# A change to a kernel

A Trainium2 kernel in raw Bass. Each change is traced through the code before it is run; then its result is given, and at the end why.

## The inputs

From the reference program:

~~~python
D_MODEL = 1024
BATCH = 1
SEQ = 4096
DEPTH = 1
DEC_BATCH = 8
DEC_SEQ = 16
PAST_LEN = 1024
CHUNK = 64
SSD_WIDTH = D_MODEL // 2
SSD_HEAD_DIM = 64
SSD_HEADS = SSD_WIDTH // SSD_HEAD_DIM
SSD_GROUPS = 2
SSD_HEADS_PER_GROUP = SSD_HEADS // SSD_GROUPS
SSD_STATE = 128
CONV_WIDTH = 4
CONV_DIM = SSD_WIDTH + 2 * SSD_GROUPS * SSD_STATE
GMLP_WIDTH = D_MODEL - SSD_WIDTH
GMLP_GROUPS = 8
GMLP_GROUP_DIM = GMLP_WIDTH // GMLP_GROUPS
GMLP_CHUNK = 128
IN_PROJ = SSD_WIDTH + CONV_DIM + SSD_HEADS + 2 * GMLP_WIDTH
N_EXPERT_GROUPS = 4
EXPERTS_PER_GROUP = 8
N_EXPERTS = N_EXPERT_GROUPS * EXPERTS_PER_GROUP
TOP_K_IN_GROUP = 2
D_EXPERT = 256
MOE_BLOCK = 128
EPS = 1e-6
kernel_name = "hybrid_ssd_gmlp_hmoe_stream_step"
~~~

The reference program's inputs, by name, type and shape:

~~~text
x_prompt: float32 [1, 4096, 1024]
x_sample: float32 [8, 16, 1024]
cache_conv: float32 [1, 8, 3, 1024]
state_ssm: float32 [1, 8, 8, 64, 128]
norm1_g: float32 [1, 1024]
w_in: float32 [1, 1024, 2568]
conv_w: float32 [1, 4, 1024]
conv_b: float32 [1, 1024]
dt_bias: float32 [1, 8]
a_log: float32 [1, 8]
d_skip: float32 [1, 8]
ssm_norm_g: float32 [1, 512]
ln_v_g: float32 [1, 512]
ln_v_b: float32 [1, 512]
w_spatial: float32 [1, 8, 128, 128]
b_spatial: float32 [1, 8, 128]
w_out: float32 [1, 1024, 1024]
norm2_g: float32 [1, 1024]
w_router_group: float32 [1, 1024, 4]
b_router_group: float32 [1, 4]
w_router_expert: float32 [1, 1024, 32]
b_router_expert: float32 [1, 32]
w_gate: float32 [1, 32, 1024, 256]
w_up: float32 [1, 32, 1024, 256]
w_down: float32 [1, 32, 256, 1024]
final_norm_g: float32 [1024]
~~~

## The kernel

This version passes the check below. Parts that the changes do not touch are left out, as marked.

~~~python
from contextlib import ExitStack
import concourse.bass as bass
from concourse import mybir
F32 = mybir.dt.float32
I32 = mybir.dt.int32
U32 = mybir.dt.uint32
ALU = mybir.AluOpType
ACT = mybir.ActivationFunctionType
AX = mybir.AxisListType
P = 128
D = 1024
KD = D // P
SEQ = 4096
NP = SEQ // P
NT = NP + 1
T = NT * P
SB, SL = 8, 16
H, HD = 8, 64
G, N = 2, 128
W = H * HD
CD = W + 2 * G * N
CB = CD // P
CW = 4
INP = W + CD + H + 2 * W
COL_Z, COL_X, COL_DT, COL_GU, COL_GV = 0, W, W + CD, W + CD + H, W + CD + H + W
NG, EG = 4, 8
NE = NG * EG
DE = 256
NR = NG + NE
R_G1, R_CBIAS, R_CW = 0, KD, KD + CB
R_BSP = R_CW + CW * CB
R_SG = R_BSP + H
R_BSS = R_SG + W // P
NROW = R_BSS + H
N_ROWS = 6
N_CONST = 3 + 2 + 3 + 2 + 1
W_GROUPS = ((COL_X, 512), (COL_X + 512, 512 + H), (COL_GU, 512), (COL_GV, 512), (COL_Z, 512))
NINIT = NE * T // P // 8
NBLK = 2 * T // P + NE
EPS = 1e-6
ARTANH = (2.000000007681758, 0.6666632164140268, 0.40024595229739224, 0.27965157758356346, 0.28157778304302755)
BIG = 1e30
class Steps:
    def __init__(self, eng, sem, fence=lambda n, k: None):
        self.eng, self.sem, self.base, self.n, self.fence = eng, sem, 0, 0, fence
    def inc(self, ins):
        self.n += 1
        ins.then_inc(self.sem, 1)
    def wait(self):
        self.eng.wait_ge(self.sem, self.base + self.n)
        self.fence(self.base, 0)
    def link(self, ins):
        self.inc(ins)
        self.wait()
    def loop_begin(self, per_turn):
        self.before, self.per_turn = self.base + self.n, per_turn
    def loop_at(self, turn):
        self.base, self.n = turn * self.per_turn + self.before, 0
    def loop_end(self, turns):
        assert self.n == self.per_turn, (self.n, self.per_turn)
        self.base, self.n = self.before + turns * self.per_turn, 0
def after(eng, sem, n):
    if isinstance(n, int) and n <= 0:
        return
    eng.wait_ge(sem, n)
DVE_TURN, POOL_TURN = 100, 32
GB = 4
WSLOTS = 4
def build(nc, x_prompt, x_sample, cache_conv, state_ssm, norm1_g, w_in, conv_w, conv_b, dt_bias, a_log,
# ... lines 70 to 73 left out
    with ctx:
        def sb(name, shape, dt=F32):
            return ctx.enter_context(nc.sbuf_tensor(name, shape, dt))
        def ps(name, shape):
            return ctx.enter_context(nc.psum_tensor(name, shape, F32))
        def sem(name):
            return ctx.enter_context(nc.semaphore(name))
        x2_d = nc.dram_tensor("x2_rows", [T + P, D], F32).ap()
        h2_d = nc.dram_tensor("h2_rows", [T + P, D], F32).ap()
        slot_d = nc.dram_tensor("slot_tokens", [NE * T + P, 2], F32).ap()
        W_IN = KD * INP
        ARENA = W_IN + KD * D
        arena = sb("arena", [P, ARENA])
# ... lines 87 to 97 left out
        neg_half = sb("neg_half", [P, 2])
        tok_id = sb("tok_id", [P, 1])
        g2_b = sb("g2_b", [P, D])
        lng_b = sb("lng_b", [P, W])
        lnb_b = sb("lnb_b", [P, W])
# ... lines 103 to 111 left out
        x_res = [sb(f"x_res{u}", [P, D]) for u in range(2)]
        hT = [sb(f"hT{u}", [P, KD, P]) for u in range(2)]
        xbc = sb("xbc", [P, CD])
        xT = sb("xT", [P, CB, P + CW - 1])
# ... lines 116 to 118 left out
        gu = [sb("gu", [P, W])] * 2
# ... lines 120 to 130 left out
        h2 = sb("h2", [P, D])
# ... lines 132 to 142 left out
        sq = sb("sq", [P, 4])
        rs = sb("rs", [P, 8])
# ... lines 145 to 154 left out
        slots_f = slots[:, :].bitcast(F32)
        spare = sb("spare", [P, 4])
# ... lines 157 to 161 left out
        tok_i = sb("tok_i", [P, P], I32)
        wt = sb("wt", [P, P])
        hb2 = [gv[:, 0:DE], gv[:, DE:2 * DE]]
        PB = [ps(f"PB{u}", [P, 512]) for u in range(2)]
        TB = [ps(f"TB{u}", [P, 4, P]) for u in range(2)]
        SS = ps("SS", [P, 2, 512])
        YB = ps("YB", [P, 512])
        MB = ps("MB", [P, 512])
# ... lines 170 to 174 left out
        names = """consts w_scaled eout_a cols_full cols_out ws_full ws_out
# ... lines 176 to 184 left out
            smp_zero smp_cache_T smp_cache_out smp_ws_T smp_ws_out smp_st_T smp_st_out smp_masks smp_dec_full
            smp_dec_out smp_new stateT_full stateT_out
            tab_cols tab_rows rows_ready lists_T lists_out tables gx_T gx_out0 gx_out1 gu_full silu_out hb_ready hbT_full hbT_out
            dn_full dn_out0 dn_out1 fin_sq fin_r fin_out""".split()
        s = {n: sem(n) for n in names}
        x_loaded = [sem(f"x_loaded{u}") for u in range(2)]
        res_loaded = [sem(f"res_loaded{u}") for u in range(2)]
# ... lines 192 to 194 left out
        x2_stored, h2_stored = sem("x2_stored"), sem("h2_stored")
        convp_stored, convs_stored, ssm_stored = (sem(n) for n in ("convp_stored", "convs_stored", "ssm_stored"))
        smp_loaded = sem("smp_loaded")
        w_loaded, wd_loaded = sem("w_loaded"), sem("wd_loaded")
        lists_loaded = sem("lists_loaded")
        gathered = [sem(f"gathered{n}") for n in range(GB)]
        added = sem("added")
        fx_loaded = [sem(f"fx_loaded{r}") for r in range(4)]
        fy_stored = [sem(f"fy_stored{u}") for u in range(2)]
        gf_loaded, pool_fin, slots_set = (sem(n) for n in ("gf_loaded", "pool_fin", "slots_set"))
        dve_step, pool_step = sem("dve_step"), sem("pool_step")
        x_tiles = x_prompt.rearrange("a (t p) d -> (a t) p d", p=P)
        y_tiles = y_prompt.rearrange("a (t p) d -> (a t) p d", p=P)
        x2_tiles = x2_d.rearrange("(t p) d -> t p d", p=P)
        h2_tiles = h2_d.rearrange("(t p) d -> t p d", p=P)
        def at_tile(tiles, t):
            if isinstance(t, int):
                return tiles[t, :, :]
            return tiles[bass.ds(t, 1), :, :].rearrange("a p d -> (a p) d")
        def input_tile(t):
            if isinstance(t, int) and t == NP:
                return x_sample.rearrange("b l d -> (b l) d")
            return at_tile(x_tiles, t)
        used = [0]
        def take(n):
            used[0] += n
            assert used[0] <= ARENA, used[0]
            return arena[:, used[0] - n:used[0]]
        CMW = SB * (P + SL)
# ... lines 224 to 234 left out
        used[0] = 0
        WSLOT = KD * 2 * DE + 2 * D
        SLOT_AT = [(k + WSLOTS - 1) % WSLOTS * WSLOT for k in range(WSLOTS)]
        SLOT = [arena[:, a:a + WSLOT] for a in SLOT_AT]
        assert sample_end <= SLOT_AT[0], sample_end
        FB = 4
        x_row = [take(D) for _ in range(FB)]
        used[0] = WSLOTS * WSLOT
        gf_b = take(D)
        fin_o = [take(D) for _ in range(2)]
        fin_s = take(D)
        def half(b):
            return slice(4 * b, 4 * b + 4)
        def flat(ap):
            return ap.rearrange("p a b -> p (a b)")
        class Turn:
# ... lines 251 to 257 left out
        def over_tiles(eng, turn, steps=None, per_turn=0):
# ... lines 259 to 279 left out
        def block_of(t):
            return lambda c: t[:, c * P:(c + 1) * P]
# ... lines 282 to 404 left out
        def pe_sample_setup(pe):
            pe.wait_ge(smp_loaded, 16 * (SB + 2))
            pe.wait_ge(s["state_ready"], NP + 1)
            R = SB * (CW - 1)
# ... lines 409 to 546 left out
        def act_x2sq(act, i, j, u):
            act.wait_ge(s["x2_half"], 2 * (i + 1))
            after(act, h2_stored, 16 * i)
            after(act, s["h2T_full"], 2 * i)
            nc.scalar.activation(h2[:, :], x_res[u][:, :], ACT.Square, accum_out=sq[:, 1:2]).then_inc(s["x2sq_ready"], 1)
        def act_xsq(act, j, u):
            act.wait_ge(x_loaded[u], 16 * (j + 1))
            nc.scalar.activation(flat(hT[u][:, :, :]), x_in[u][:, :], ACT.Square, accum_out=sq[:, 0:1]).then_inc(s["xsq_ready"], 1)
        def act_xT(act, t, u):
            for b in range(2):
                act.wait_ge(s["xT_full"], 2 * t + 1 + b)
                nc.scalar.activation(hT[u][:, half(b), :], TB[b][:, :, :], ACT.Copy).then_inc(s["xT_out"], 1)
        def act_h2T(act, i):
            for b in range(2):
                act.wait_ge(s["h2T_full"], 2 * i - 1 + b)
                nc.scalar.activation(tT[:, half(b), :], TB[b][:, :, :], ACT.Copy).then_inc(s["h2T_out"], 1)
        def act_sample_setup(act):
            R = SB * (CW - 1)
# ... lines 565 to 580 left out
        def act_phase1(act):
            for u in range(2):
                if u == 1:
                    act.wait_ge(s["xr_ready"], 1)
                act_xsq(act, 0, u)
                act_xT(act, u, u)
            act.wait_ge(s["proj0"], 1)
            nc.scalar.activation(xbc[:, 0:512], PB[0][:, :], ACT.Copy).then_inc(s["xbc0_out"], 1)
            act.wait_ge(s["proj1"], 1)
            nc.scalar.activation(xbc[:, 512:], PB[1][:, :], ACT.Copy).then_inc(s["xbc1_out"], 1)
            act.wait_ge(s["proj_gu"], 1)
            nc.scalar.activation(gu[0][:, :], PB[0][:, :], ACT.Gelu_apprx_tanh).then_inc(s["gu_out"], 1)
            act.wait_ge(s["proj_gv"], 1)
            nc.scalar.activation(gv[:, :], PB[1][:, :], ACT.Gelu_apprx_tanh).then_inc(s["gv_out"], 1)
            act.wait_ge(const_loaded, 16 * N_CONST)
            nc.scalar.activation(aneg_b[:, :], alog_b, ACT.Exp).then_inc(s["eout_a"], 1)
            act.wait_ge(s["dtneg_ready"], 1)
            nc.scalar.activation(dtw[:, 2, :], dtw[:, 1, :], ACT.Exp).then_inc(s["dtexp_ready"], 1)
            act.wait_ge(s["proj_z"], 1)
            nc.scalar.activation(zz[0][:, :], PB[1][:, :], ACT.Copy).then_inc(s["z_out"], 1)
            over_tiles(act, lambda tn: act_turn(act, tn))
        V = nc.vector
        def per_head(ap):
            return ap.rearrange("p (h a) -> p h a", a=1).broadcast_to([P, H, HD])
        def heads(ap):
            return ap.rearrange("p (h d) -> p h d", h=H)
# ... lines 607 to 706 left out
        def over(mask, n):
            return mask[:, :].rearrange("p (a t) -> p a t", a=1).broadcast_to([P, n, P])
        def dve_scale_x(dve, t, u):
            dve.wait_ge(s["xr_ready"], t + 1)
            V.tensor_scalar(x_in[u][:, :], x_in[u][:, :], rs[:, 0:1], None, ALU.mult).then_inc(s["x_scaled"], 1)
# ... lines 712 to 753 left out
        def dve_slots(dve, st, i):
# ... lines 755 to 769 left out
            st.link(V.scalar_tensor_tensor(out=rt[:, 1:2], in0=k2, scalar=float(T), in1=p2, op0=ALU.mult, op1=ALU.add))
            after(dve, scattered, 32 * (i - 1))
            st.inc(V.tensor_scalar(slots[:, 0:2], rt[:, 0:2], float(NE * T), None, ALU.add))
            for k, weight in enumerate((w1, w2)):
                st.inc(V.tensor_copy(slots_f[:, 2 + 2 * k:3 + 2 * k], tok_id[:, :]))
                st.inc(V.tensor_copy(slots_f[:, 3 + 2 * k:4 + 2 * k], weight))
            st.wait()
            V.tensor_scalar(tok_id[:, :], tok_id[:, :], float(P), None, ALU.add).then_inc(s["slots_ready"], 1)
            dve.wait_ge(s["slots_ready"], i)
        def dve_sample_masks(dve, st):
# ... lines 780 to 800 left out
        def dve_phase1(dve):
            st = Steps(dve, dve_step)
            V.memset(xT[:, :, 0:CW - 1], 0.0).then_inc(s["halo_saved"], 1)
            st.inc(V.memset(carry[:, :], 0.0))
            V.memset(state[:, :], 0.0).then_inc(s["state_ready"], 1)
            dve_scale_x(dve, 0, 0)
            dve_scale_x(dve, 1, 1)
            dve.wait_ge(s["cols_full"], 1)
            V.tensor_copy(cols[:, :], MB[:, 0:NROW]).then_inc(s["cols_out"], 1)
            dve.wait_ge(s["consts"], 1)
            st.link(V.tensor_scalar(place_i, place_i, P - 1, None, ALU.bitwise_and))
            V.tensor_scalar(slot_init[:, :, 0], place_i, float(T), None, ALU.add).then_inc(slots_set, 1)
            dve.wait_ge(s["cols_out"], 1)
            for g, (c, n) in enumerate(W_GROUPS):
                dve.wait_ge(win_loaded[g], 16)
                for k in range(KD):
                    ins = V.tensor_scalar(w_in_sb[:, k, c:c + n], w_in_sb[:, k, c:c + n], cols[:, R_G1 + k:R_G1 + k + 1], None, ALU.mult)
                ins.then_inc(s["w_scaled"], 1)
            dve.wait_ge(s["eout_a"], 1)
            st.link(V.tensor_scalar(aneg_b[:, :], aneg_b[:, :], -1.0, None, ALU.mult))
            dve_dt(dve, st, 0)
            dve_v(dve, st, 0)
            dve.wait_ge(s["ws_full"], 1)
            for b in range(2):
                V.tensor_tensor(wsT[:, half(b), :], SS[:, b, :].rearrange("p (h t) -> p h t", h=4), over(tri, 4),
                                ALU.mult).then_inc(s["ws_out"], 1)
            dve.wait_ge(wout_loaded, 16)
            for k in range(W // P):
                ins = V.tensor_scalar(w_out_sb[:, k, :], w_out_sb[:, k, :], cols[:, R_SG + k:R_SG + k + 1], None, ALU.mult)
            ins.then_inc(s["w_scaled"], 1)
            over_tiles(dve, lambda tn: dve_turn(dve, st, tn), st, DVE_TURN)
            return st
        def fence(n, k):
            if not isinstance(n, int):
                nc.gpsimd.tensor_tensor(spare[:, k:k + 1], neg_half[:, 0:1], neg_half[:, 0:1], ALU.mult)
        def root(pool, st, out, in_, scale, n):
            st.link(nc.gpsimd.tensor_scalar(out, in_, scale, EPS, ALU.mult, ALU.add))
            return nc.gpsimd.tensor_tensor(out, out, neg_half[:, 0:n], ALU.pow)
# ... lines 839 to 864 left out
        def pool_v(pool, st, t):
            pool.wait_ge(s["bn_ready"], t + 1)
            fence(t, 1)
            root(pool, st, rs[:, 4:5], mv[:, 1:2], 1.0, 1).then_inc(s["vr_ready"], 1)
# ... lines 869 to 896 left out
        def pool_phase1(pool):
            g = nc.gpsimd
            st = Steps(pool, pool_step, fence)
            def select(out, in_, op, fill, base, pattern, mult):
                st.link(g.affine_select(out=out, in_=in_, compare_op=op, fill=fill, base=base, pattern=pattern,
                                        channel_multiplier=mult))
            st.inc(g.memset(neg_half[:], -0.5))
            st.inc(g.memset(ident[:], 0.0))
            st.inc(g.memset(ones[:], 1.0))
            st.inc(g.memset(row_s[:], 1.0))
            st.link(g.memset(slot_init[:], 0))
            select(ident[:], ident[:], ALU.not_equal, 1.0, 0, [[-1, P]], 1)
            select(tri[:], ones[:], ALU.is_ge, 0.0, 0, [[1, P]], -1)
            select(stri[:], ones[:], ALU.is_gt, 0.0, 0, [[1, P]], -1)
            q_of = blk_s[:].rearrange("p (q l) -> p q l", q=SB)
            select(row_s[:], row_s[:], ALU.is_ge, 0.0, 0, [[-SL, SB]], 1)
            select(row_s[:], row_s[:], ALU.is_ge, 0.0, SL - 1, [[SL, SB]], -1)
            select(q_of, ones[:].rearrange("p (q l) -> p q l", q=SB), ALU.is_ge, 0.0, 0, [[-SL, SB], [0, SL]], 1)
            select(q_of, q_of, ALU.is_ge, 0.0, SL - 1, [[SL, SB], [0, SL]], -1)
            st.link(g.tensor_tensor(tri_s[:], tri[:], blk_s[:], ALU.mult))
            st.inc(g.iota(iota_i[:, 0:NG], pattern=[[1, NG]], base=-NG, channel_multiplier=0))
            st.inc(g.iota(iota_i[:, NG:NR], pattern=[[1, NE]], base=-NE, channel_multiplier=0))
            st.inc(g.iota(place_i, pattern=[[1, NINIT]], base=0, channel_multiplier=NINIT % P))
            st.link(g.iota(iota_i[:, NR:NR + 1], pattern=[[1, 1]], base=0, channel_multiplier=1))
            st.inc(g.tensor_copy(iota_g[:], iota_i[:, 0:NG]))
            st.inc(g.tensor_copy(iota_e[:], iota_i[:, NG:NR]))
            st.inc(g.tensor_copy(tok0[:], iota_i[:, NR:NR + 1]))
            g.tensor_copy(tok_id[:], iota_i[:, NR:NR + 1]).then_inc(s["consts"], 1)
            for t in range(2):
                pool.wait_ge(s["xsq_ready"], t + 1)
                if t == 1:
                    pool.wait_ge(s["x_scaled"], 1)
                root(pool, st, rs[:, 0:1], sq[:, 0:1], 1.0 / D, 1).then_inc(s["xr_ready"], 1)
            pool_dt(pool, st, 0)
            pool_v(pool, st, 0)
            over_tiles(pool, lambda tn: pool_turn(pool, st, tn), st, POOL_TURN)
            return st
        def sp_turn(sp, tn):
# ... lines 935 to 939 left out
            if tn.prev:
                sp.wait_ge(s["h2_ready"], i)
                sp.dma_start(at_tile(x2_tiles, i - 1), x_res[v][:, :]).then_inc(x2_stored, 16)
                sp.dma_start(at_tile(h2_tiles, i - 1), h2[:, :]).then_inc(h2_stored, 16)
            if tn.end:
                sp.dma_start(at_tile(x2_tiles, NT), x_res[v][:, :]).then_inc(x2_stored, 16)
                sp.dma_start(at_tile(h2_tiles, NT), h2[:, :]).then_inc(h2_stored, 16)
            if tn.next:
                after(sp, x2_stored, 16 * i)
                sp.dma_start(x_res[v][:, :], input_tile(i + 1)).then_inc(res_loaded[v], 16)
            if isinstance(i, int) and i == NP - 1:
                sp.wait_ge(s["xbc1_out"], NP)
                sp.dma_start(conv_prompt[0, 0, :, :], xbc[P - CW + 1:, :]).then_inc(convp_stored, 16)
                sp.wait_ge(s["dt_done"], NT)
                sp.dma_start(cache_sb[0:SB * (CW - 1), :], cache_conv.rearrange("a q l c -> (a q l) c")).then_inc(smp_loaded, 16)
# ... lines 955 to 965 left out
        def store_states(sp):
            sp.wait_ge(s["smp_new"], 8)
            sp.dma_start(ssm_sample.rearrange("a q (b h) d n -> (h d) (a q) b n", b=4), st_old).then_inc(ssm_stored, 16)
            sp.wait_ge(s["stateT_out"], 1)
            sp.dma_start(ssm_prompt.rearrange("a q (b h) d n -> (h d) (a q b) n", b=4),
                         tmp[:, :].rearrange("p (b n) -> p b n", b=4)).then_inc(ssm_stored, 16)
# ... lines 972 to 974 left out
            def small(dst, src, loaded=const_loaded):
                sp.dma_start(dst, src).then_inc(loaded, 16)
                count[loaded] += 1
# ... lines 978 to 1009 left out
        TAB_SLOT, TAB_NTH, TAB_EXPERT, TAB_PEND = 0, 1, 2, 3
        hTb = xdt[:, 0:2 * P].rearrange("p (k t) -> p k t", k=2)
        silu_g = [ycat[:, 0:DE], ycat[:, DE:2 * DE]]
        YBv = YB[:, 0:2 * P].rearrange("p (k t) -> p k t", k=2)
        list_rows = h2[:, 0:2 * P]
        g_buf = [x_in[0][:, :], x_in[1][:, :], flat(xc[:, :, :]), flat(dec[:, :, :])]
        y_buf = [x_res[0][:, :], x_res[1][:, :], flat(tT[:, :, :]), flat(wsT[:, :, :])]
        SURE = 2 * T // P // 2
        PAIRS = NBLK // 2
        def entry(eng, row, at, low, high):
            return eng.value_load(tab[0:1, row, at:at + 1], min_val=low, max_val=high)
        def pairs_used(eng):
            return eng.value_load(misc[0:1, 0:1], min_val=SURE, max_val=PAIRS)
        def over_pairs(eng, step):
            used = pairs_used(eng)
            for j in range(PAIRS):
                if j < SURE:
                    step(2 * j)
                    step(2 * j + 1)
                else:
                    with eng.If(j < used):
                        step(2 * j)
                        step(2 * j + 1)
            return used
        def dve_tables(dve, st):
# ... lines 1035 to 1077 left out
            dve.wait_ge(s["tab_rows"], 1)
            V.tensor_copy(tab[0:1, :, :], MB[0:1, :].rearrange("p (a b) -> p a b", a=4)).then_inc(s["tables"], 1)
            dve.wait_ge(s["lists_T"], 1)
            V.tensor_copy(tok_i[:, :], PB[1][:, 0:P]).then_inc(s["lists_out"], 1)
            V.tensor_copy(wt[:, :], PB[1][:, P:2 * P]).then_inc(s["lists_out"], 1)
        def load_row(sp, q, r):
            sp.dma_start(x_row[r], at_tile(x2_tiles, FB * q + r)).then_inc(fx_loaded[r], 16)
        def sp_phase2(sp):
            def of(x, e):
                return x[0, e, :, :] if isinstance(e, int) else x[0, bass.ds(e, 1), :, :].rearrange("a k n -> (a k) n")
            def load_gate_up(e, slot):
                gup = SLOT[slot][:, 0:KD * 2 * DE].rearrange("p (k n) -> p k n", k=KD)
                sp.dma_start(gup[:, :, 0:DE], of(w_gate, e).rearrange("(k p) n -> p k n", p=P)).then_inc(w_loaded, 16)
                sp.dma_start(gup[:, :, DE:], of(w_up, e).rearrange("(k p) n -> p k n", p=P)).then_inc(w_loaded, 16)
            def load_down(e, slot):
                dn = SLOT[slot][:, KD * 2 * DE:].rearrange("p (k n) -> p k n", k=2)
                sp.dma_start(dn, of(w_down, e).rearrange("(k p) n -> p k n", p=P)).then_inc(w_loaded, 16)
            sp.wait_ge(s["x2_half"], 2 * NT)
            load_gate_up(0, 0)
            load_down(0, 0)
            store_states(sp)
            sp.wait_ge(s["tables"], 1)
            sp.wait_ge(ssm_stored, 32)
            experts = sp.value_load(misc[0:1, 1:2], min_val=1, max_val=NE)
            for k in range(1, NE):
                with sp.If(k < experts):
                    expert = entry(sp, TAB_EXPERT, k, 0, NE - 1)
                    sp.wait_ge(w_loaded, 48 * k)
                    if k >= WSLOTS:
                        before = entry(sp, TAB_PEND, k - WSLOTS, 1, NBLK + 1)
                        sp.wait_ge(s["gu_full"], before)
                        load_gate_up(expert, k % WSLOTS)
                        sp.wait_ge(s["dn_full"], before)
                        load_down(expert, k % WSLOTS)
                    else:
                        load_gate_up(expert, k)
                        load_down(expert, k)
            sp.dma_start(gf_b, final_norm_g.rearrange("(a n) -> a n", a=1).broadcast_to([P, D])).then_inc(gf_loaded, 16)
        def pool_phase2(pool):
            pool.wait_ge(s["rows_ready"], 1)
            pool.wait_ge(scattered, 32 * NT)
            pool.wait_ge(h2_stored, 16 * (NT + 1))
            nc.gpsimd.indirect_dma_start(out=list_rows, out_offset=None, in_=slot_d.rearrange("(r n) a -> r (n a)", n=P),
                                         in_offset=bass.IndirectOffsetOnAxis(ap=row_i[:, 0:1], axis=0)).then_inc(lists_loaded, 16)
            pool.wait_ge(s["lists_out"], 2)
            pool.wait_ge(s["tables"], 1)
            def gather(b):
                n = b % GB
                after(pool, s["gx_T"], 2 * (b - GB + 1))
                nc.gpsimd.indirect_dma_start(out=g_buf[n], out_offset=None, in_=h2_d[:, :],
                                             in_offset=bass.IndirectOffsetOnAxis(ap=tok_i[:, b:b + 1], axis=0)).then_inc(gathered[n], 16)
            def step(b):
                gather(b + 3)
                after(pool, added, 16 * b)
                for k in range(2):
                    pool.wait_ge(s[f"dn_out{k}"], b + 1)
                nc.gpsimd.indirect_dma_start(out=x2_d[:, :], in_=y_buf[b % GB], in_offset=None, compute_op=ALU.add,
                                             out_offset=bass.IndirectOffsetOnAxis(ap=tok_i[:, b:b + 1], axis=0)).then_inc(added, 16)
                if b % 2 and b // 2 >= SURE - 1:
                    pool.wait_ge(gathered[(b + 3) % GB], 16 * ((b + 3) // GB + 1))
            for n in range(3):
                gather(n)
            return over_pairs(pool, step)
        def pe_rows(pe, b):
            pe.wait_ge(gathered[b % GB], 16 * (b // GB + 1))
            for k in range(2):
                after(pe, s[f"gx_out{k}"], b)
                for c in range(4):
                    mm = nc.tensor.transpose(TB[k][:, c, :], g_buf[b % GB][:, (4 * k + c) * P:(4 * k + c + 1) * P], ident[:])
                mm.then_inc(s["gx_T"], 1)
        def pe_gate_up(pe, b):
            u = b % 2
            slot = entry(pe, TAB_SLOT, b, 0, SLOT_AT[0])
            pe.wait_ge(w_loaded, entry(pe, TAB_NTH, b, 1, NE) * 48)
            for k in range(2):
                pe.wait_ge(s[f"gx_out{k}"], b + 1)
            after(pe, s["hb_ready"], b - 1)
            for k in range(KD):
                mm = nc.tensor.matmul(PB[u][:, :], hT[u][:, k, :], arena[:, bass.ds(slot + k * 2 * DE, 2 * DE)],
                                      start=k == 0, stop=k == KD - 1)
            mm.then_inc(s["gu_full"], 1)
# ... lines 1159 to 1168 left out
        def pe_phase2(pe):
# ... lines 1170 to 1175 left out
            def step(b):
                u = b % 2
                pe_gate_up(pe, b + 1)
                slot = entry(pe, TAB_SLOT, b, 0, SLOT_AT[0])
                pe.wait_ge(s["hb_ready"], b + 1)
                after(pe, s["hbT_out"], b)
                for k in range(2):
                    mm = nc.tensor.transpose(YBv[:, k, :], hb2[u][:, k * P:(k + 1) * P], ident[:])
                mm.then_inc(s["hbT_full"], 1)
                pe_rows(pe, b + 2)
                pe.wait_ge(s["hbT_out"], b + 1)
                for n in range(2):
                    after(pe, s[f"dn_out{n}"], b)
                    for k in range(2):
                        mm = nc.tensor.matmul(SS[:, n, :], hTb[:, k, :],
                                              arena[:, bass.ds(slot + KD * 2 * DE + k * D + n * 512, 512)],
                                              start=k == 0, stop=k == 1)
                mm.then_inc(s["dn_full"], 1)
            pe_rows(pe, 0)
            pe_rows(pe, 1)
            pe_gate_up(pe, 0)
            over_pairs(pe, step)
        def act_phase2(act):
            act.wait_ge(x2_stored, 16 * (NT + 1))
            act.wait_ge(s["lists_out"], 2)
            act.wait_ge(s["tables"], 1)
            def rows0(b):
                u = b % 2
                act.wait_ge(s["gx_T"], 2 * b + 1)
                after(act, s["gu_full"], b)
                nc.scalar.activation(hT[u][:, half(0), :], TB[0][:, :, :], ACT.Copy).then_inc(s["gx_out0"], 1)
            def silu(b):
                u = b % 2
                act.wait_ge(s["gu_full"], b + 2)
                after(act, s["hb_ready"], b - 1)
                nc.scalar.activation(silu_g[u], PB[u][:, 0:DE], ACT.Silu).then_inc(s["silu_out"], 1)
            def step(b):
                act.wait_ge(s["hbT_full"], b + 1)
                after(act, s["dn_full"], b + 1)
                nc.scalar.activation(hTb, YBv, ACT.Copy).then_inc(s["hbT_out"], 1)
                silu(b + 1)
                rows0(b + 2)
                act.wait_ge(s["dn_full"], b + 2)
                after(act, added, 16 * (b - GB + 1))
                nc.scalar.activation(y_buf[b % GB][:, 0:512], SS[:, 0, :], ACT.Copy, scale=wt[:, b:b + 1]).then_inc(s["dn_out0"], 1)
            rows0(0)
            rows0(1)
            silu(0)
            return over_pairs(act, step)
        def dve_phase2(dve, st):
            def rows1(b):
                u = b % 2
                dve.wait_ge(s["gx_T"], 2 * b + 2)
                after(dve, s["gu_full"], b)
                V.tensor_copy(hT[u][:, half(1), :], TB[1][:, :, :]).then_inc(s["gx_out1"], 1)
            def gate(b):
                u = b % 2
                dve.wait_ge(s["silu_out"], b + 1)
                after(dve, s["hbT_full"], b - 1)
                V.tensor_tensor(hb2[u], silu_g[u], PB[u][:, DE:], ALU.mult).then_inc(s["hb_ready"], 1)
            def step(b):
                gate(b + 1)
                rows1(b + 2)
                dve.wait_ge(s["dn_full"], b + 2)
                after(dve, added, 16 * (b - GB + 1))
                V.tensor_scalar(y_buf[b % GB][:, 512:], SS[:, 1, :], wt[:, b:b + 1], None, ALU.mult).then_inc(s["dn_out1"], 1)
            dve.wait_ge(x2_stored, 16 * (NT + 1))
            dve.wait_ge(convs_stored, 16 * CW)
            dve.wait_ge(s["tables"], 1)
            rows1(0)
            rows1(1)
            gate(0)
            return over_pairs(dve, step)
        LAST = NP // FB
        def over_out(eng, turn):
            for r in range(FB):
                turn(0, r)
            with eng.Fori(1, LAST - 1) as q:
                for r in range(FB):
                    turn(q, r)
            for t in range(NP - FB, NT):
                turn(t // FB, t % FB)
        def whole(eng, used):
            eng.wait_ge(s["gx_T"], 4 * used + 4)
            eng.wait_ge(s["dn_full"], 2 * used + 1)
        def sp_phase3(sp):
            used = pairs_used(sp)
            sp.wait_ge(added, 32 * used)
            whole(sp, used)
            for r in range(FB):
                load_row(sp, 0, r)
            def turn(q, r):
                t = FB * q + r
                sp.wait_ge(s["fin_out"], t + 1)
                known = isinstance(t, int)
                out = y_sample.rearrange("b l d -> (b l) d") if known and t == NP else at_tile(y_tiles, t)
                sp.dma_start(out, fin_o[r % 2]).then_inc(fy_stored[r % 2], 16)
                if not known or t + FB <= NP:
                    load_row(sp, q + 1, r)
            over_out(sp, turn)
            for u in range(2):
                sp.wait_ge(fy_stored[u], 16 * (NP // 2 + 1 - u))
            for sm, n in ((convp_stored, 1), (convs_stored, CW), (ssm_stored, 2), (x2_stored, NT + 1), (h2_stored, NT + 1)):
                sp.wait_ge(sm, 16 * n)
        def pool_phase3(pool, used):
            def turn(q, r):
                t = FB * q + r
                o = r % 2
                pool.wait_ge(s["fin_sq"], t + 1)
                after(pool, s["fin_out"], t - 1)
                fence(t, 2)
                nc.gpsimd.tensor_scalar(rs[:, o:o + 1], sq[:, o:o + 1], 1.0 / D, EPS, ALU.mult, ALU.add).then_inc(pool_fin, 1)
                pool.wait_ge(pool_fin, t + 1)
                nc.gpsimd.tensor_tensor(rs[:, o:o + 1], rs[:, o:o + 1], neg_half[:, 0:1], ALU.pow).then_inc(s["fin_r"], 1)
            fence(used, 3)
            over_out(pool, turn)
        def act_phase3(act, used):
            def turn(q, r):
                t = FB * q + r
                act.wait_ge(fx_loaded[r], 16 * (q + 1))
                after(act, s["fin_r"], t - 1)
                after(act, s["fin_sq"], t)
                nc.scalar.activation(fin_s, x_row[r], ACT.Square, accum_out=sq[:, r % 2:r % 2 + 1]).then_inc(s["fin_sq"], 1)
            over_out(act, turn)
        def dve_phase3(dve, used):
            def turn(q, r):
                t = FB * q + r
                o = r % 2
                dve.wait_ge(fx_loaded[r], 16 * (q + 1))
                dve.wait_ge(s["fin_r"], t + 1)
                after(dve, fy_stored[o], 16 * (2 * q + r // 2))
                V.scalar_tensor_tensor(out=fin_o[o], in0=x_row[r], scalar=rs[:, o:o + 1], in1=gf_b,
                                       op0=ALU.mult, op1=ALU.mult).then_inc(s["fin_out"], 1)
            dve.wait_ge(gf_loaded, 16)
            over_out(dve, turn)
        block = ctx.enter_context(nc.Block())
        @block.tensor
        def _(pe):
            pe_phase1(pe)
            pe_phase2(pe)
        @block.scalar
        def _(act):
            act_phase1(act)
            act_phase3(act, act_phase2(act))
        @block.vector
        def _(dve):
            st = dve_phase1(dve)
            dve_tables(dve, st)
            dve_phase3(dve, dve_phase2(dve, st))
        @block.gpsimd
        def _(pool):
            st = pool_phase1(pool)
            pool_phase3(pool, pool_phase2(pool))
        @block.sync
        def _(sp):
            sp_phase1(sp)
            sp_phase2(sp)
            sp_phase3(sp)
_INS = ["x_prompt", "x_sample", "cache_conv", "state_ssm", "norm1_g", "w_in", "conv_w", "conv_b", "dt_bias", "a_log",
        "d_skip", "ssm_norm_g", "ln_v_g", "ln_v_b", "w_spatial", "b_spatial", "w_out", "norm2_g",
        "w_router_group", "b_router_group", "w_router_expert", "b_router_expert", "w_gate", "w_up", "w_down",
        "final_norm_g"]
_OUTS = [(1, SEQ, D), (SB, SL, D), (1, 1, CW - 1, CD), (1, 1, H, HD, N), (1, SB, CW - 1, CD), (1, SB, H, HD, N),
         (1, SB, SL, W)]
def kernel(**inputs):
# ... lines 1341 to 1345 left out
    for name in _INS:
        a = _np.ascontiguousarray(inputs[name])
        arrays[f"in_{name}"] = a
        args.append(nc.dram_tensor(f"in_{name}", a.shape, mybir.dt.from_np(a.dtype), kind="ExternalInput").ap())
    for i, shape in enumerate(_OUTS):
        args.append(nc.dram_tensor(f"out_{i}", shape, F32, kind="ExternalOutput").ap())
# ... lines 1352 to 1355 left out
~~~

## The check

Each version is built for the chip and then run in the instruction-level simulator with its race detector on. The run must end, and the outputs must be finite and agree with the reference within bounds. A version can fail by a data race, a semaphore race, a deadlock, NaN or inf, wrong values, a read of memory that it has not written, or a refusal by the build. The simulator fills memory that was never written with NaN and refuses most reads of bytes that still belong to an earlier tile.

## Change 1, to the kernel above

~~~diff
--- before.py
+++ after.py
@@ -63,7 +63,8 @@
     if isinstance(n, int) and n <= 0:
         return
     eng.wait_ge(sem, n)
-DVE_TURN, POOL_TURN = 100, 32
+LATER = 8192
+DVE_TURN, POOL_TURN = 104, 32
 GB = 4
 WSLOTS = 4
 def build(nc, x_prompt, x_sample, cache_conv, state_ssm, norm1_g, w_in, conv_w, conv_b, dt_bias, a_log,
@@ -78,8 +79,9 @@
             return ctx.enter_context(nc.psum_tensor(name, shape, F32))
         def sem(name):
             return ctx.enter_context(nc.semaphore(name))
-        x2_d = nc.dram_tensor("x2_rows", [T + P, D], F32).ap()
+        x2_d = nc.dram_tensor("x2_rows", [T, D], F32).ap()
         h2_d = nc.dram_tensor("h2_rows", [T + P, D], F32).ap()
+        first_d = nc.dram_tensor("first_rows", [T, D], F32).ap()
         slot_d = nc.dram_tensor("slot_tokens", [NE * T + P, 2], F32).ap()
         W_IN = KD * INP
         ARENA = W_IN + KD * D
@@ -185,7 +187,7 @@
             smp_zero smp_cache_T smp_cache_out smp_ws_T smp_ws_out smp_st_T smp_st_out smp_masks smp_dec_full
             smp_dec_out smp_new stateT_full stateT_out
             tab_cols tab_rows rows_ready lists_T lists_out tables gx_T gx_out0 gx_out1 gu_full silu_out hb_ready hbT_full hbT_out
-            dn_full dn_out0 dn_out1 fin_sq fin_r fin_out""".split()
+            dn_full dn_out0 dn_out1 idx_out x2_added first_added fin_mean fin_sq fin_r fin_out all_stored""".split()
         s = {n: sem(n) for n in names}
         x_loaded = [sem(f"x_loaded{u}") for u in range(2)]
         res_loaded = [sem(f"res_loaded{u}") for u in range(2)]
@@ -198,15 +200,15 @@
         w_loaded, wd_loaded = sem("w_loaded"), sem("wd_loaded")
         lists_loaded = sem("lists_loaded")
         gathered = [sem(f"gathered{n}") for n in range(GB)]
-        added = sem("added")
-        fx_loaded = [sem(f"fx_loaded{r}") for r in range(4)]
-        fy_stored = [sem(f"fy_stored{u}") for u in range(2)]
-        gf_loaded, pool_fin, slots_set = (sem(n) for n in ("gf_loaded", "pool_fin", "slots_set"))
+        first_set, first_kept = sem("first_set"), sem("first_kept")
+        first_back, x2_back, y_stored = ([sem(f"{n}{u}") for u in range(2)] for n in ("first_back", "x2_back", "y_stored"))
+        gf_loaded, slots_set = (sem(n) for n in ("gf_loaded", "slots_set"))
         dve_step, pool_step = sem("dve_step"), sem("pool_step")
         x_tiles = x_prompt.rearrange("a (t p) d -> (a t) p d", p=P)
         y_tiles = y_prompt.rearrange("a (t p) d -> (a t) p d", p=P)
         x2_tiles = x2_d.rearrange("(t p) d -> t p d", p=P)
         h2_tiles = h2_d.rearrange("(t p) d -> t p d", p=P)
+        first_tiles = first_d.rearrange("(t p) d -> t p d", p=P)
         def at_tile(tiles, t):
             if isinstance(t, int):
                 return tiles[t, :, :]
@@ -216,6 +218,8 @@
                 return x_sample.rearrange("b l d -> (b l) d")
             return at_tile(x_tiles, t)
         used = [0]
+        def flat_of(ap):
+            return ap.rearrange("p a b -> p (a b)")
         def take(n):
             used[0] += n
             assert used[0] <= ARENA, used[0]
@@ -237,12 +241,11 @@
         SLOT_AT = [(k + WSLOTS - 1) % WSLOTS * WSLOT for k in range(WSLOTS)]
         SLOT = [arena[:, a:a + WSLOT] for a in SLOT_AT]
         assert sample_end <= SLOT_AT[0], sample_end
-        FB = 4
-        x_row = [take(D) for _ in range(FB)]
         used[0] = WSLOTS * WSLOT
         gf_b = take(D)
-        fin_o = [take(D) for _ in range(2)]
-        fin_s = take(D)
+        f_buf = [take(D) for _ in range(2)]
+        m_buf = [take(D), xbc[:, :]]
+        xr_buf = [flat_of(xT[:, :, :])[:, 0:D], g2_b[:, :]]
         def half(b):
             return slice(4 * b, 4 * b + 4)
         def flat(ap):
@@ -770,9 +773,12 @@
             st.link(V.scalar_tensor_tensor(out=rt[:, 1:2], in0=k2, scalar=float(T), in1=p2, op0=ALU.mult, op1=ALU.add))
             after(dve, scattered, 32 * (i - 1))
             st.inc(V.tensor_scalar(slots[:, 0:2], rt[:, 0:2], float(NE * T), None, ALU.add))
-            for k, weight in enumerate((w1, w2)):
-                st.inc(V.tensor_copy(slots_f[:, 2 + 2 * k:3 + 2 * k], tok_id[:, :]))
+            for k, (mine, other, weight) in enumerate(((k1, k2, w1), (k2, k1, w2))):
+                st.inc(V.tensor_scalar(slots_f[:, 2 + 2 * k:3 + 2 * k], mine, other, float(LATER), ALU.is_gt, ALU.mult))
                 st.inc(V.tensor_copy(slots_f[:, 3 + 2 * k:4 + 2 * k], weight))
+            st.wait()
+            for k in range(2):
+                st.inc(V.tensor_tensor(slots_f[:, 2 + 2 * k:3 + 2 * k], slots_f[:, 2 + 2 * k:3 + 2 * k], tok_id[:, :], ALU.add))
             st.wait()
             V.tensor_scalar(tok_id[:, :], tok_id[:, :], float(P), None, ALU.add).then_inc(s["slots_ready"], 1)
             dve.wait_ge(s["slots_ready"], i)
@@ -941,8 +947,8 @@
                 sp.wait_ge(s["h2_ready"], i)
                 sp.dma_start(at_tile(x2_tiles, i - 1), x_res[v][:, :]).then_inc(x2_stored, 16)
                 sp.dma_start(at_tile(h2_tiles, i - 1), h2[:, :]).then_inc(h2_stored, 16)
+                sp.dma_start(at_tile(first_tiles, i - 1), g2_b[:, :]).then_inc(first_set, 16)
             if tn.end:
-                sp.dma_start(at_tile(x2_tiles, NT), x_res[v][:, :]).then_inc(x2_stored, 16)
                 sp.dma_start(at_tile(h2_tiles, NT), h2[:, :]).then_inc(h2_stored, 16)
             if tn.next:
                 after(sp, x2_stored, 16 * i)
@@ -1011,9 +1017,10 @@
         hTb = xdt[:, 0:2 * P].rearrange("p (k t) -> p k t", k=2)
         silu_g = [ycat[:, 0:DE], ycat[:, DE:2 * DE]]
         YBv = YB[:, 0:2 * P].rearrange("p (k t) -> p k t", k=2)
-        list_rows = h2[:, 0:2 * P]
+        list_rows = gu[0][:, 0:2 * P]
         g_buf = [x_in[0][:, :], x_in[1][:, :], flat(xc[:, :, :]), flat(dec[:, :, :])]
         y_buf = [x_res[0][:, :], x_res[1][:, :], flat(tT[:, :, :]), flat(wsT[:, :, :])]
+        first_i, last_i, smp_i = (lng_b[:, k * P:(k + 1) * P].bitcast(I32) for k in range(3))
         SURE = 2 * T // P // 2
         PAIRS = NBLK // 2
         def entry(eng, row, at, low, high):
@@ -1078,10 +1085,17 @@
             dve.wait_ge(s["tab_rows"], 1)
             V.tensor_copy(tab[0:1, :, :], MB[0:1, :].rearrange("p (a b) -> p a b", a=4)).then_inc(s["tables"], 1)
             dve.wait_ge(s["lists_T"], 1)
-            V.tensor_copy(tok_i[:, :], PB[1][:, 0:P]).then_inc(s["lists_out"], 1)
+            st.link(V.tensor_copy(first_i, PB[1][:, 0:P]))
+            V.tensor_scalar(tok_i[:, :], first_i, LATER - 1, None, ALU.bitwise_and).then_inc(s["lists_out"], 1)
             V.tensor_copy(wt[:, :], PB[1][:, P:2 * P]).then_inc(s["lists_out"], 1)
-        def load_row(sp, q, r):
-            sp.dma_start(x_row[r], at_tile(x2_tiles, FB * q + r)).then_inc(fx_loaded[r], 16)
+            early, last_f = lnb_b[:, 0:P], lnb_b[:, P:2 * P]
+            st.link(V.tensor_copy(last_f, first_i))
+            st.link(V.tensor_scalar(early, last_f, float(LATER), 2.0 * LATER, ALU.is_lt, ALU.mult))
+            st.link(V.scalar_tensor_tensor(out=last_f, in0=last_f, scalar=float(-LATER), in1=early, op0=ALU.add, op1=ALU.add))
+            st.inc(V.tensor_copy(last_i, last_f))
+            st.link(V.tensor_scalar(early, last_f, float(SEQ), 2.0 * LATER, ALU.is_lt, ALU.mult))
+            st.link(V.scalar_tensor_tensor(out=last_f, in0=last_f, scalar=float(-SEQ), in1=early, op0=ALU.add, op1=ALU.add))
+            V.tensor_copy(smp_i, last_f).then_inc(s["idx_out"], 1)
         def sp_phase2(sp):
             def of(x, e):
                 return x[0, e, :, :] if isinstance(e, int) else x[0, bass.ds(e, 1), :, :].rearrange("a k n -> (a k) n")
@@ -1093,6 +1107,7 @@
                 dn = SLOT[slot][:, KD * 2 * DE:].rearrange("p (k n) -> p k n", k=2)
                 sp.dma_start(dn, of(w_down, e).rearrange("(k p) n -> p k n", p=P)).then_inc(w_loaded, 16)
             sp.wait_ge(s["x2_half"], 2 * NT)
+            sp.dma_start(gf_b, final_norm_g.rearrange("(a n) -> a n", a=1).broadcast_to([P, D])).then_inc(gf_loaded, 16)
             load_gate_up(0, 0)
             load_down(0, 0)
             store_states(sp)
@@ -1112,32 +1127,61 @@
                     else:
                         load_gate_up(expert, k)
                         load_down(expert, k)
-            sp.dma_start(gf_b, final_norm_g.rearrange("(a n) -> a n", a=1).broadcast_to([P, D])).then_inc(gf_loaded, 16)
         def pool_phase2(pool):
             pool.wait_ge(s["rows_ready"], 1)
             pool.wait_ge(scattered, 32 * NT)
-            pool.wait_ge(h2_stored, 16 * (NT + 1))
             nc.gpsimd.indirect_dma_start(out=list_rows, out_offset=None, in_=slot_d.rearrange("(r n) a -> r (n a)", n=P),
                                          in_offset=bass.IndirectOffsetOnAxis(ap=row_i[:, 0:1], axis=0)).then_inc(lists_loaded, 16)
             pool.wait_ge(s["lists_out"], 2)
             pool.wait_ge(s["tables"], 1)
+            pool.wait_ge(h2_stored, 16 * (NT + 1))
+            def rows_of(dram, out, index, b, done, last=T - 1):
+                nc.gpsimd.indirect_dma_start(out=out, out_offset=None, in_=dram, bounds_check=last, oob_is_err=False,
+                                             in_offset=bass.IndirectOffsetOnAxis(ap=index[:, b:b + 1], axis=0)).then_inc(done, 16)
+            def rows_to(dram, src, index, b, done, last=T - 1):
+                nc.gpsimd.indirect_dma_start(out=dram, in_=src, in_offset=None, bounds_check=last, oob_is_err=False,
+                                             out_offset=bass.IndirectOffsetOnAxis(ap=index[:, b:b + 1], axis=0)).then_inc(done, 16)
             def gather(b):
                 n = b % GB
                 after(pool, s["gx_T"], 2 * (b - GB + 1))
-                nc.gpsimd.indirect_dma_start(out=g_buf[n], out_offset=None, in_=h2_d[:, :],
-                                             in_offset=bass.IndirectOffsetOnAxis(ap=tok_i[:, b:b + 1], axis=0)).then_inc(gathered[n], 16)
+                rows_of(h2_d[:, :], g_buf[n], tok_i, b, gathered[n], T + P - 1)
+            def residual(b):
+                after(pool, s["x2_added"], b - 1)
+                rows_of(x2_d[:, :], xr_buf[b % 2], last_i, b, x2_back[b % 2])
+            def earlier(b):
+                after(pool, first_kept, 16 * b)
+                after(pool, s["fin_sq"], b - 1)
+                rows_of(first_d[:, :], m_buf[b % 2], last_i, b, first_back[b % 2])
             def step(b):
-                gather(b + 3)
-                after(pool, added, 16 * b)
                 for k in range(2):
                     pool.wait_ge(s[f"dn_out{k}"], b + 1)
-                nc.gpsimd.indirect_dma_start(out=x2_d[:, :], in_=y_buf[b % GB], in_offset=None, compute_op=ALU.add,
-                                             out_offset=bass.IndirectOffsetOnAxis(ap=tok_i[:, b:b + 1], axis=0)).then_inc(added, 16)
+                rows_to(first_d[:, :], y_buf[b % GB], first_i, b, first_kept)
+                gather(b + 3)
+                residual(b + 1)
+                pool.wait_ge(s["fin_sq"], b + 1)
+                r = rs[:, b % 2:b % 2 + 1]
+                nc.gpsimd.tensor_scalar(r, sq[:, b % 2:b % 2 + 1], 1.0 / D, EPS, ALU.mult, ALU.add).then_inc(s["fin_mean"], 1)
+                pool.wait_ge(s["fin_mean"], b + 1)
+                nc.gpsimd.tensor_tensor(r, r, neg_half[:, 0:1], ALU.pow).then_inc(s["fin_r"], 1)
+                earlier(b + 1)
+                pool.wait_ge(s["fin_out"], b + 1)
+                rows_to(y_prompt.rearrange("a n d -> (a n) d"), f_buf[b % 2], last_i, b, y_stored[b % 2], SEQ - 1)
+                rows_to(y_sample.rearrange("a n d -> (a n) d"), f_buf[b % 2], smp_i, b, y_stored[b % 2], P - 1)
                 if b % 2 and b // 2 >= SURE - 1:
                     pool.wait_ge(gathered[(b + 3) % GB], 16 * ((b + 3) // GB + 1))
+                    pool.wait_ge(x2_back[0], 16 * ((b + 1) // 2 + 1))
+                    pool.wait_ge(first_back[0], 16 * ((b + 1) // 2))
             for n in range(3):
                 gather(n)
-            return over_pairs(pool, step)
+            pool.wait_ge(s["idx_out"], 1)
+            pool.wait_ge(x2_stored, 16 * NT)
+            pool.wait_ge(convs_stored, 16 * CW)
+            pool.wait_ge(first_set, 16 * NT)
+            residual(0)
+            used = over_pairs(pool, step)
+            for u in range(2):
+                pool.wait_ge(y_stored[u], 32 * used)
+            nc.gpsimd.tensor_tensor(spare[:, 3:4], neg_half[:, 0:1], neg_half[:, 0:1], ALU.mult).then_inc(s["all_stored"], 1)
         def pe_rows(pe, b):
             pe.wait_ge(gathered[b % GB], 16 * (b // GB + 1))
             for k in range(2):
@@ -1196,7 +1240,7 @@
             pe_gate_up(pe, 0)
             over_pairs(pe, step)
         def act_phase2(act):
-            act.wait_ge(x2_stored, 16 * (NT + 1))
+            act.wait_ge(x2_stored, 16 * NT)
             act.wait_ge(s["lists_out"], 2)
             act.wait_ge(s["tables"], 1)
             def rows0(b):
@@ -1216,12 +1260,15 @@
                 silu(b + 1)
                 rows0(b + 2)
                 act.wait_ge(s["dn_full"], b + 2)
-                after(act, added, 16 * (b - GB + 1))
+                after(act, first_kept, 16 * (b - GB + 1))
+                after(act, s["x2_added"], b - GB + 1)
                 nc.scalar.activation(y_buf[b % GB][:, 0:512], SS[:, 0, :], ACT.Copy, scale=wt[:, b:b + 1]).then_inc(s["dn_out0"], 1)
+                act.wait_ge(s["first_added"], b + 1)
+                nc.scalar.activation(h2[:, :], f_buf[b % 2], ACT.Square, accum_out=sq[:, b % 2:b % 2 + 1]).then_inc(s["fin_sq"], 1)
             rows0(0)
             rows0(1)
             silu(0)
-            return over_pairs(act, step)
+            over_pairs(act, step)
         def dve_phase2(dve, st):
             def rows1(b):
                 u = b % 2
@@ -1237,77 +1284,32 @@
                 gate(b + 1)
                 rows1(b + 2)
                 dve.wait_ge(s["dn_full"], b + 2)
-                after(dve, added, 16 * (b - GB + 1))
+                after(dve, first_kept, 16 * (b - GB + 1))
                 V.tensor_scalar(y_buf[b % GB][:, 512:], SS[:, 1, :], wt[:, b:b + 1], None, ALU.mult).then_inc(s["dn_out1"], 1)
-            dve.wait_ge(x2_stored, 16 * (NT + 1))
+                f = f_buf[b % 2]
+                for k in range(2):
+                    dve.wait_ge(s[f"dn_out{k}"], b + 1)
+                dve.wait_ge(x2_back[b % 2], 16 * (b // 2 + 1))
+                after(dve, y_stored[b % 2], 32 * (b // 2))
+                V.tensor_tensor(f, y_buf[b % GB], xr_buf[b % 2], ALU.add).then_inc(s["x2_added"], 1)
+                dve.wait_ge(s["x2_added"], b + 1)
+                after(dve, first_back[b % 2], 16 * ((b + 1) // 2))
+                V.tensor_tensor(f, f, m_buf[b % 2], ALU.add).then_inc(s["first_added"], 1)
+                dve.wait_ge(s["fin_r"], b + 1)
+                V.scalar_tensor_tensor(out=f, in0=f, scalar=rs[:, b % 2:b % 2 + 1], in1=gf_b, op0=ALU.mult,
+                                       op1=ALU.mult).then_inc(s["fin_out"], 1)
+            dve.wait_ge(x2_stored, 16 * NT)
             dve.wait_ge(convs_stored, 16 * CW)
             dve.wait_ge(s["tables"], 1)
             rows1(0)
             rows1(1)
             gate(0)
-            return over_pairs(dve, step)
-        LAST = NP // FB
-        def over_out(eng, turn):
-            for r in range(FB):
-                turn(0, r)
-            with eng.Fori(1, LAST - 1) as q:
-                for r in range(FB):
-                    turn(q, r)
-            for t in range(NP - FB, NT):
-                turn(t // FB, t % FB)
-        def whole(eng, used):
-            eng.wait_ge(s["gx_T"], 4 * used + 4)
-            eng.wait_ge(s["dn_full"], 2 * used + 1)
-        def sp_phase3(sp):
-            used = pairs_used(sp)
-            sp.wait_ge(added, 32 * used)
-            whole(sp, used)
-            for r in range(FB):
-                load_row(sp, 0, r)
-            def turn(q, r):
-                t = FB * q + r
-                sp.wait_ge(s["fin_out"], t + 1)
-                known = isinstance(t, int)
-                out = y_sample.rearrange("b l d -> (b l) d") if known and t == NP else at_tile(y_tiles, t)
-                sp.dma_start(out, fin_o[r % 2]).then_inc(fy_stored[r % 2], 16)
-                if not known or t + FB <= NP:
-                    load_row(sp, q + 1, r)
-            over_out(sp, turn)
-            for u in range(2):
-                sp.wait_ge(fy_stored[u], 16 * (NP // 2 + 1 - u))
-            for sm, n in ((convp_stored, 1), (convs_stored, CW), (ssm_stored, 2), (x2_stored, NT + 1), (h2_stored, NT + 1)):
+            dve.wait_ge(gf_loaded, 16)
+            over_pairs(dve, step)
+        def sp_end(sp):
+            sp.wait_ge(s["all_stored"], 1)
+            for sm, n in ((convp_stored, 1), (convs_stored, CW), (ssm_stored, 2), (x2_stored, NT), (h2_stored, NT + 1)):
                 sp.wait_ge(sm, 16 * n)
-        def pool_phase3(pool, used):
-            def turn(q, r):
-                t = FB * q + r
-                o = r % 2
-                pool.wait_ge(s["fin_sq"], t + 1)
-                after(pool, s["fin_out"], t - 1)
-                fence(t, 2)
-                nc.gpsimd.tensor_scalar(rs[:, o:o + 1], sq[:, o:o + 1], 1.0 / D, EPS, ALU.mult, ALU.add).then_inc(pool_fin, 1)
-                pool.wait_ge(pool_fin, t + 1)
-                nc.gpsimd.tensor_tensor(rs[:, o:o + 1], rs[:, o:o + 1], neg_half[:, 0:1], ALU.pow).then_inc(s["fin_r"], 1)
-            fence(used, 3)
-            over_out(pool, turn)
-        def act_phase3(act, used):
-            def turn(q, r):
-                t = FB * q + r
-                act.wait_ge(fx_loaded[r], 16 * (q + 1))
-                after(act, s["fin_r"], t - 1)
-                after(act, s["fin_sq"], t)
-                nc.scalar.activation(fin_s, x_row[r], ACT.Square, accum_out=sq[:, r % 2:r % 2 + 1]).then_inc(s["fin_sq"], 1)
-            over_out(act, turn)
-        def dve_phase3(dve, used):
-            def turn(q, r):
-                t = FB * q + r
-                o = r % 2
-                dve.wait_ge(fx_loaded[r], 16 * (q + 1))
-                dve.wait_ge(s["fin_r"], t + 1)
-                after(dve, fy_stored[o], 16 * (2 * q + r // 2))
-                V.scalar_tensor_tensor(out=fin_o[o], in0=x_row[r], scalar=rs[:, o:o + 1], in1=gf_b,
-                                       op0=ALU.mult, op1=ALU.mult).then_inc(s["fin_out"], 1)
-            dve.wait_ge(gf_loaded, 16)
-            over_out(dve, turn)
         block = ctx.enter_context(nc.Block())
         @block.tensor
         def _(pe):
@@ -1316,21 +1318,21 @@
         @block.scalar
         def _(act):
             act_phase1(act)
-            act_phase3(act, act_phase2(act))
+            act_phase2(act)
         @block.vector
         def _(dve):
             st = dve_phase1(dve)
             dve_tables(dve, st)
-            dve_phase3(dve, dve_phase2(dve, st))
+            dve_phase2(dve, st)
         @block.gpsimd
         def _(pool):
-            st = pool_phase1(pool)
-            pool_phase3(pool, pool_phase2(pool))
+            pool_phase1(pool)
+            pool_phase2(pool)
         @block.sync
         def _(sp):
             sp_phase1(sp)
             sp_phase2(sp)
-            sp_phase3(sp)
+            sp_end(sp)
 _INS = ["x_prompt", "x_sample", "cache_conv", "state_ssm", "norm1_g", "w_in", "conv_w", "conv_b", "dt_bias", "a_log",
         "d_skip", "ssm_norm_g", "ln_v_g", "ln_v_b", "w_spatial", "b_spatial", "w_out", "norm2_g",
         "w_router_group", "b_router_group", "w_router_expert", "b_router_expert", "w_gate", "w_up", "w_down",
~~~

### Trace

1. Hunks in order.
   - `LATER = 8192`; `DVE_TURN` goes 100 to 104.
   - `x2_d` loses its pad tile; `first_d` is added.
   - Semaphores: `added`, `fx_loaded`, `fy_stored`, `pool_fin` go. `idx_out`, `x2_added`, `first_added`, `first_kept`, `first_set`, `first_back`, `x2_back`, `y_stored`, `fin_mean`, `all_stored` arrive.
   - Buffers: `f_buf`, `m_buf` (arena, `xbc`), `xr_buf` (`xT`, `g2_b`).
   - `dve_slots` marks the later expert's token.
   - `sp_turn` fills `first_d` and drops the x2 pad store.
   - `list_rows` moves to `gu`; index tables lie in `lng_b`, scratch in `lnb_b`.
   - The `gf_b` load moves to the front of `sp_phase2`.
   - Phase 2 on Pool, ACT and DVE absorbs phase 3; `sp_end` closes.

2. Step count. `dve_slots` had four `st.inc` in its loop and now has 4 + 2 = 6. The constant rises by 4, which fits two tiles per loop turn, as the `u` parity suggests. `over_tiles` is left out; the two changes agree under that reading. The adds follow `st.wait()`, and the `tok_id` update follows another.

3. Index arithmetic, with T = 4224.
   - First copy of token 100: value 100. `first_i` is in bounds; `last` is 100 - 8192 + 16384 = 8292 > 4223, skipped.
   - Later copy: 8292. `first_d` skips it, `tok_i` is 8292 & 8191 = 100, `last` is 100, and `smp` is 100 - 4096 + 16384, skipped.
   - Later copy of token 4100: `last` 4100 exceeds SEQ - 1, so `y_prompt` skips it; `smp` is 4, in bounds of P - 1.
   - Pad 4224: skipped by `first_d`; `last` is 12416, `smp` 8320, both skipped. `tok_i` 4224..4351 stays inside `h2_d`.
   All values are exact in fp32.

4. Index table ordering on DVE. `first_i` is linked before `tok_i`. The `last_i` copy is only `inc`, but the next `link` waits for the total before `last_f` is overwritten. `smp_i` raises `idx_out` after every earlier step was waited for. Pool waits `idx_out` before `residual(0)` and before any `first_i` use. The last phase-1 readers of `lng_b`, `lnb_b` lie in left-out lines.

5. Arena. WSLOT = 8*512 + 2048 = 6144; four slots end at 24576. `gf_b`, two `f_buf` and `m_buf[0]` end at 28672, against ARENA = 20544 + 8192 = 28736. Does the early `gf_b` DMA hit live weights? This range lies in the last 4160 columns, inside the output-projection part by its size. SP first waits `x2_half` >= 2*NT, the same wait that frees slot 0 (18432..24576), which also covers part of those weights. `sample_end <= SLOT_AT[0]` keeps sample data away. DVE waits `gf_loaded` 16.

6. Rows skipped by bounds: are the stale bytes NaN? `xT` (8*131 = 1048 >= 1024), `g2_b` and `xbc` hold phase-1 data; `m_buf[0]` holds output weights. Block 0 adds `m_buf[0]` without a load, since the pool starts with `earlier(1)`. The printed selection makes `first` the lower expert id; if blocks ascend by expert, block 0 has no later row, so its output is wholly skipped. The table's order is in left-out lines, which is the main value risk. Every square is finite and EPS keeps the base of `pow` positive.

7. Old readers of reused buffers.
   - `g2_b` is source of NT DMAs; Pool waits `first_set` 16*NT before any residual. The first of those DMAs follows `h2_ready`.
   - `x_res`: ACT and DVE wait `x2_stored` 16*NT, exactly the remaining stores; the pad store is gone.
   - `h2` written by ACT: its last DMA reader counts in `h2_stored` 16*(NT+1), waited on by Pool before `gather(0)`; gathered → gx_T → ... → `first_added` → ACT carries that order.
   - `list_rows` in `gu`: `rows_ready` and `scattered` 32*NT come after the last tile's route.
   - `xbc`: `conv_prompt` reads it at NP-1, and tile NP overwrites it in left-out ACT lines; Pool waits `convs_stored` 16*CW before `residual(0)`, and `earlier(1)` is issued behind that wait.

8. Trips. b=0: Pool waits `dn_out` 1, stores first, gathers 3, issues `residual(1)`. DVE needs `x2_back[0]` 16 (from `residual(0)`), adds, skips `first_back`, raises `first_added` 1; ACT squares, Pool produces `fin_r` 1, DVE scales, Pool issues both y scatters. `earlier(1)` waits `first_kept` 16, which its own store meets.
   b=1: `first_back[1]` threshold 16*(2//2) = 16, from `earlier(1)`. b=2: `first_back[0]` 16*(3//2) = 16, from `earlier(2)`; `x2_back[0]` 32, from `residual(2)`; `y_stored[0]` 32.
   Middle b=41: `x2_back[1]` 16*21, loads 1,3..41, 21 of them. `first_back[1]` 16*21 likewise. No wait needs a later operation; PE's rows b+3 need `gather(b+3)`, issued after `dn_out` b+1, which PE's own `dn_full` supports.

9. Overwrites. `xr_buf[b%2]`: `x2_added` >= b-1 covers reader b-2. `m_buf[b%2]`: `fin_sq` >= b-1 covers `first_added` of b-2. `y_buf` on ACT: `first_kept` and `x2_added` cover b-4; DVE waited its own `x2_added`. `f_buf`: `y_stored[b%2]` 32*(b//2) covers both scatters of b-2. `sq`, `rs` cycle behind `fin_r` and `fin_out`. ACT's `h2` rewrite is ordered by first_added(b+1) after fin_r(b).

10. Shared DMA semaphores. The Trainium skill's DMA page warns that two DMAs in flight on one semaphore can meet a partial wait. `first_kept`: `earlier(b+1)` waits the full count before the next store. `x2_back`, `first_back`: the reuse waits imply the previous load landed. `y_stored`: both DMAs of one block share it, but thresholds are 32 per block and the next pair comes behind `fin_out`. `first_set` is waited only at its total.

11. DRAM order. Block b's first-row store can overlap `earlier(b)`, as DVE raises `dn_out1` before waiting `first_back`. Bytes: the store touches tokens whose lower expert is this one, the load those whose higher expert is; these are disjoint. The y scatters of b and b+1 also overlap in time; each token has one later copy, so rows differ. A detector that took the whole tensor would object; nothing printed settles that.

12. Tail. For odd b from pair SURE-1 = 32 on, Pool waits gather b+3, `x2_back[0]` 16*((b+1)//2+1), `first_back[0]` 16*((b+1)//2). At b=65: 34 residual loads (0..66) and 33 earlier loads, both exact. Highest index b+3 = 100 < 128. Then `y_stored` 32*used per parity, then `all_stored`, for which SP waits. Pool's new arithmetic uses SBUF only; `fin_mean` separates the two steps.

13. Weighing. No certain fault appears. The riskiest access is the `first_d` load beside its store: `after(pool, first_kept, 16 * b)` orders all lower blocks, and disjoint rows close the rest. Residual doubts are detector granularity and expert order in left-out lines. The forecast is a pass.

Verdict before the run: it passes the check (chance of passing: 77 in 100).

### Result

The version passed the check. It also gave the right result on a Trainium2 chip.

## Why change 1 passed

A near version failed with a semaphore race:

~~~text
SemaphoreRace: Pool (I-21895) increments semaphore 245:x2_back from 16 to 32 and is not ordered after DVE (I-19314)'s wait for it >= 16, which can be met by Pool (I-21872) (incremented it to 16) and also by this update: on hardware the wait may pass after either.
~~~

From that version to this one (the hunks that bear on the fault; 4 others are left out):

~~~diff
--- before.py
+++ after.py
@@ -201,5 +201,6 @@
         lists_loaded = sem("lists_loaded")
         gathered = [sem(f"gathered{n}") for n in range(GB)]
-        first_kept, first_back, x2_back, y_stored = (sem(n) for n in ("first_kept", "first_back", "x2_back", "y_stored"))
+        first_set, first_kept = sem("first_set"), sem("first_kept")
+        first_back, x2_back, y_stored = ([sem(f"{n}{u}") for u in range(2)] for n in ("first_back", "x2_back", "y_stored"))
         gf_loaded, slots_set = (sem(n) for n in ("gf_loaded", "slots_set"))
         dve_step, pool_step = sem("dve_step"), sem("pool_step")
@@ -1145,9 +1148,9 @@
             def residual(b):
                 after(pool, s["x2_added"], b - 1)
-                rows_of(x2_d[:, :], xr_buf[b % 2], last_i, b, x2_back)
+                rows_of(x2_d[:, :], xr_buf[b % 2], last_i, b, x2_back[b % 2])
             def earlier(b):
                 after(pool, first_kept, 16 * b)
                 after(pool, s["fin_sq"], b - 1)
-                rows_of(first_d[:, :], m_buf[b % 2], last_i, b, first_back)
+                rows_of(first_d[:, :], m_buf[b % 2], last_i, b, first_back[b % 2])
             def step(b):
                 for k in range(2):
@@ -1163,10 +1166,10 @@
                 earlier(b + 1)
                 pool.wait_ge(s["fin_out"], b + 1)
-                rows_to(y_prompt.rearrange("a n d -> (a n) d"), f_buf[b % 2], last_i, b, y_stored, SEQ - 1)
-                rows_to(y_sample.rearrange("a n d -> (a n) d"), f_buf[b % 2], smp_i, b, y_stored, P - 1)
+                rows_to(y_prompt.rearrange("a n d -> (a n) d"), f_buf[b % 2], last_i, b, y_stored[b % 2], SEQ - 1)
+                rows_to(y_sample.rearrange("a n d -> (a n) d"), f_buf[b % 2], smp_i, b, y_stored[b % 2], P - 1)
                 if b % 2 and b // 2 >= SURE - 1:
                     pool.wait_ge(gathered[(b + 3) % GB], 16 * ((b + 3) // GB + 1))
-                    pool.wait_ge(x2_back, 16 * (b + 2))
-                    pool.wait_ge(first_back, 16 * (b + 2))
+                    pool.wait_ge(x2_back[0], 16 * ((b + 1) // 2 + 1))
+                    pool.wait_ge(first_back[0], 16 * ((b + 1) // 2))
             for n in range(3):
                 gather(n)
@@ -1286,9 +1290,9 @@
                 for k in range(2):
                     dve.wait_ge(s[f"dn_out{k}"], b + 1)
-                dve.wait_ge(x2_back, 16 * (b + 1))
-                after(dve, y_stored, 32 * (b - 1))
+                dve.wait_ge(x2_back[b % 2], 16 * (b // 2 + 1))
+                after(dve, y_stored[b % 2], 32 * (b // 2))
                 V.tensor_tensor(f, y_buf[b % GB], xr_buf[b % 2], ALU.add).then_inc(s["x2_added"], 1)
                 dve.wait_ge(s["x2_added"], b + 1)
-                dve.wait_ge(first_back, 16 * (b + 1))
+                after(dve, first_back[b % 2], 16 * ((b + 1) // 2))
                 V.tensor_tensor(f, f, m_buf[b % 2], ALU.add).then_inc(s["first_added"], 1)
                 dve.wait_ge(s["fin_r"], b + 1)
~~~

The easiest place to break was the count of residual loads. `residual(b + 1)` is issued in `step(b)` behind `after(pool, s["x2_added"], b - 1)` with b+1 in place of b, so `residual(1)` has no wait on `x2_added`. DVE raises `dn_out1` before it waits for `x2_back`, so Pool can launch `residual(1)` while `residual(0)` is unconsumed.

In the near version both raised one `x2_back`. The message names DVE's wait for >= 16, met by Pool (I-21872), and Pool (I-21895) raising 16 to 32 unordered after it. By the printed thresholds and counts these are block 0's wait (`16 * (b + 1)` with b = 0), `residual(0)` and `residual(1)`.

Here `x2_back[b % 2]` separates them, and DVE waits `16 * (b // 2 + 1)`. The next raiser of `x2_back[0]`, `residual(2)`, waits for `x2_added` >= 1, which DVE raises only after its wait for 16. `first_back[b % 2]` is protected likewise through `fin_sq`. `y_stored[b % 2]` takes both scatters of a block, and DVE waits for the whole 32 before that parity's next pair.

The deciding rule is behind the message: an increment that a `>=` wait did not count, and that could help to meet it, must be ordered after that wait or after the increments that it counted. The Trainium skill's DMA page gives the chip reason: engines finish independently, so the next DMA's partial increments can fill the earlier count.

The trace in hindsight. The forecast was right. Step 10 decided it: it applied the DMA page's warning to each shared semaphore and found that reuse of a parity waits for the previous load. Steps 8 and 12 support it; b=41 needs 21 residual loads, and b=65 needs 34 residual and 33 earlier loads, all exact on recount.

Step 13 named the `first_d` load beside its store as riskiest, while the near failure lay in `x2_back`. Step 2 on two tiles per turn, step 5 on the arena layout, step 6 on expert order and finite stale bytes, and step 7 on `xbc` rested partly on left-out lines. The pass and the right chip result settle the step count, the values and, for this checker, the overlapping `first_d` and output accesses in step 11.

To carry over. When indirect loads are prefetched into two alternating buffers, check whether the next load can be issued before the consumer's wait for the previous one. If it can, and it is not ordered after the previous load's increments either, a wait on one shared semaphore for the previous load's count alone races; the cure here is a semaphore for each buffer, with thresholds counted per parity and reuse ordered after the earlier wait.
